# A change to a kernel

A Trainium2 kernel in Tile for eight cores. Each change is traced through the code before it is run; then its result is given, and at the end why.

## The inputs

From the reference program:

~~~python
D_MODEL = 1024
BATCH = 1
SEQ = 1024
DEPTH = 1
D_MIX = D_MODEL
HEAD_DIM = 128
GM_HEADS = 4
GM_WIDTH = GM_HEADS * HEAD_DIM
GM_CHUNK = 128
DN_HEADS = 4
DN_DK = 128
DN_DV = 128
DN_KEY = DN_HEADS * DN_DK
DN_VAL = DN_HEADS * DN_DV
DN_CHUNK = 64
CONV_W = 4
D_IN = 2 * GM_WIDTH + 2 * DN_KEY + 2 * DN_VAL + 2 * DN_HEADS
N_EXPERTS = 32
TOP_K = 4
D_FF = D_MODEL
SWIGLU_LIMIT = 7.0
SWIGLU_ALPHA = 1.702
MOE_BLOCK = 128
EPS = 1e-6
kernel_name = "hymba_gmlp_gdn_moe_layer"
_drawn_inputs = setup_float32
def setup_float32(seed: int = 0) -> dict:
    key = jax.random.key(0)
    ks = jax.random.split(key, 20)
    f32 = jnp.float32
    nrm = lambda k, shape, scale: jax.random.normal(k, shape, f32) * scale
    gain = lambda k, shape: 1.0 + 0.02 * jax.random.normal(k, shape, f32)
    dt = jnp.exp(jax.random.uniform(ks[8], (DEPTH, DN_HEADS), f32, np.log(1e-3), np.log(1e-1)))
    return {
        "x": nrm(ks[0], (BATCH, SEQ, D_MODEL), 1.0),
        "norm_mix_g": gain(ks[1], (DEPTH, D_MODEL)),
        "w_in": nrm(ks[2], (DEPTH, D_MODEL, D_IN), D_MODEL ** -0.5),
        "gm_norm_g": gain(ks[3], (DEPTH, GM_HEADS, HEAD_DIM)),
        "gm_ws": nrm(ks[4], (DEPTH, GM_HEADS, GM_CHUNK, GM_CHUNK), GM_CHUNK ** -0.5),
        "gm_bs": gain(ks[5], (DEPTH, GM_HEADS, GM_CHUNK)),
        "dn_conv_w": nrm(ks[6], (DEPTH, CONV_W, 3 * DN_KEY), CONV_W ** -0.5),
        "dn_a_log": jnp.log(jax.random.uniform(ks[7], (DEPTH, DN_HEADS), f32, 1.0, 16.0)),
        "dn_dt_bias": dt + jnp.log(-jnp.expm1(-dt)),
        "dn_norm_g": gain(ks[9], (DEPTH, DN_DV)),
        "w_out": nrm(ks[10], (DEPTH, D_MIX, D_MODEL), D_MIX ** -0.5),
        "norm_ffn_g": gain(ks[11], (DEPTH, D_MODEL)),
        "router_w": nrm(ks[12], (DEPTH, D_MODEL, N_EXPERTS), D_MODEL ** -0.5),
        "router_b": nrm(ks[13], (DEPTH, N_EXPERTS), 0.01),
        "exp_w_gu": nrm(ks[14], (DEPTH, N_EXPERTS, D_MODEL, 2 * D_FF), D_MODEL ** -0.5),
        "exp_b_gu": nrm(ks[15], (DEPTH, N_EXPERTS, 2 * D_FF), 0.01),
        "exp_w_down": nrm(ks[16], (DEPTH, N_EXPERTS, D_FF, D_MODEL), D_FF ** -0.5),
        "exp_b_down": nrm(ks[17], (DEPTH, N_EXPERTS, D_MODEL), 0.01),
        "final_norm_g": gain(ks[18], (D_MODEL,)),
    }
def setup_float32(seed=0):
    import zlib
    import numpy as np
    out = dict(_drawn_inputs(seed))
    spreads = {}
    factors = {'gm_norm_g': 2.924, 'exp_b_gu': 8.0, 'exp_b_down': 8.0, 'final_norm_g': 2.9}
    for name, (base, spread) in spreads.items():
        noise = np.random.default_rng([zlib.crc32(name.encode()), seed]).standard_normal(out[name].shape)
        drawn = base * np.exp(spread * noise) if base else spread * noise
        out[name] = __import__('jax').numpy.asarray(drawn.astype(out[name].dtype))
    for name, factor in factors.items():
        out[name] = (out[name] * factor).astype(out[name].dtype)
    return out
def setup_inputs():
    return {k: jnp.asarray(v).astype(jnp.bfloat16) for k, v in setup_float32(0).items()}
~~~

## The kernel

This version passes the check below. Parts that the changes do not touch are left out, as marked.

~~~python
import concourse.bass as bass
from concourse import mybir
from concourse.libnrt import PhysicalAddress, get_dma_mask_from_physical, logical_to_physical_core_id
F32 = mybir.dt.float32
BF = mybir.dt.bfloat16
U32 = mybir.dt.uint32
I32 = mybir.dt.int32
AF = mybir.ActivationFunctionType
OP = mybir.AluOpType
PSUM = bass.MemoryType.PSUM
GROUPS = [list(range(8))]
EPS = 1e-6
W = 256
NJ = W // 128
NEARLY = 4
NLATER = 4
TRASH = 1024
WARM = 16
def input_shard_spec():
    ax = ("core_a", "core_b", "hbm")
    return {
        "exp_w_gu": (None, ax, None, None),
        "exp_b_gu": (None, ax, None),
        "exp_w_down": (None, ax, None, None),
    }
def kernel(tc, ins, outs):
    nc = tc.nc
    out = outs[0]
    V, A, G, T, S = nc.vector, nc.scalar, nc.gpsimd, nc.tensor, nc.sync
    pid = nc.partition_id()
    head = pid // 2
    half = pid % 2
    chunk = half * 4 + head
    hn_all = nc.dram_tensor("hn_all", [1024, 1024], BF)
    partial = [nc.dram_tensor(f"partial{n}", [1024 + 256, 512], BF) for n in range(2)]
    const_cm = tc.tile_pool(name="const", bufs=1)
    const = const_cm.__enter__()
    wpool_cm = tc.tile_pool(name="wexp", bufs=4)
    wpool = wpool_cm.__enter__()
    ps_cm = tc.tile_pool(name="ps", bufs=1, space=PSUM)
    psp = ps_cm.__enter__()
    turn = [0]
    def bank(i, shape, dt=F32):
        return psp.tile(shape, dt, name=f"bank{i}", tag=f"bank{i}")
    def ps(shape, dt=F32):
        turn[0] = (turn[0] + 1) % 8
        return bank(turn[0], shape, dt)
    def cst(shape, dt, name):
        return const.tile(shape, dt, name=name, tag=name)
    tables = {"switch": None, "used": []}
    def nosync(first, then):
        tc.add_manual_dep(then.ins, first.ins.name,
                          mybir.DependencyInfo(mybir.DependencyClass.NoSync, mybir.DependencyReason.DATA),
                          reason="activation table")
    def sync(first, then):
        tc.add_manual_dep(then.ins, first.ins.name,
                          mybir.DependencyInfo(mybir.DependencyClass.Sync, mybir.DependencyReason.DATA), reason="order")
    def table(name):
        sw = A.preload_act_table_set(name)
        for u in tables["used"]:
            nosync(u, sw)
        if tables["switch"] is not None:
            nosync(tables["switch"], sw)
        tables["switch"], tables["used"] = sw, []
    def act_fn(*args, **kw):
        r_ = A.activation(*args, **kw)
        nosync(tables["switch"], r_)
        tables["used"].append(r_)
        return r_
    def rsqrt(out_, in_, n, by=None):
        G.tensor_scalar(out_, in_, n * EPS, None, OP.add)
        power(out_, out_)
        if by is not None:
            G.tensor_scalar(out_, out_, by, None, OP.mult)
    mhalf = cst([128, 4], F32, "mhalf")
    G.memset(mhalf[:], -0.5)
    def power(out_, in_):
        G.tensor_tensor(out_, in_, mhalf[:, 0:in_.shape[1]], OP.pow)
    x = ins["x"]
    w3 = ins["w_in"][0].rearrange("(k p) c -> p k c", p=128)
    S1 = tc.tile_pool(name="s1", bufs=1)
    cur = [S1.__enter__()]
    def sb(shape, dt, name, tag=None):
        return cur[0].tile(shape, dt, name=name, tag=tag or name)
    SE = tc.tile_pool(name="se", bufs=1, side="right")
    early = SE.__enter__()
    def se(shape, dt, name, tag=None):
        return early.tile(shape, dt, name=name, tag=tag or name)
    xt = se([128, 4, 1024], BF, "xt")
    rows = se([20, 128], BF, "rows")
    xh = se([4, 1024], BF, "xh")
    wab = se([128, 8, 8], BF, "wab")
    alog = sb([128, 4], BF, "alog")
    dtb = sb([128, 4], BF, "dtb")
    G.memset(xh[:], 0.0)
    for c in range(4):
        S.dma_start(xt[:, c, :], x[0, bass.ds(half * 512 + c * 128, 128), :])
    A.dma_start(rows[0:8, :], ins["norm_mix_g"][0].rearrange("(k p) -> k p", p=128))
    cwsrc = ins["dn_conv_w"][0]
    for i in (1, 0, 2):
        A.dma_start(rows[8 + 4 * i:12 + 4 * i, :], cwsrc[:, bass.ds(head * 128 + 512 * i, 128)])
    A.dma_start(xh[0:3, :], x[0, 509:512, :])
    table("natural_log_exp_and_others")
    G.dma_start(alog[:], ins["dn_a_log"][0:1, :].to_broadcast([128, 4]))
    G.dma_start(dtb[:], ins["dn_dt_bias"][0:1, :].to_broadcast([128, 4]))
    S.dma_start(wab[:], w3[:, :, 3072:3080])
    wqkv = se([128, 8, 3, 128], BF, "wqkv")
    for i in (1, 2, 0):
        S.dma_start(wqkv[:, :, i, :], w3[:, :, bass.ds(head * 128 + 1024 + 512 * i, 128)])
    wz = se([128, 8, 128], BF, "wz")
    S.dma_start(wz[:], w3[:, :, bass.ds(head * 128 + 2560, 128)])
    dng = se([128, 128], BF, "dng")
    S.dma_start(dng[:], ins["dn_norm_g"][0:1, :].to_broadcast([128, 128]))
    rows2 = se([12, 128], BF, "rows2")
    S.dma_start(rows2[0:4, :], ins["gm_bs"][0])
    S.dma_start(rows2[4:12, :], ins["norm_ffn_g"][0].rearrange("(k p) -> k p", p=128))
    wgm = se([128, 8, 1024], BF, "wgm")
    for k in range(0, 8, 4):
        S.dma_start(wgm[:, k:k + 4, :], w3[:, k:k + 4, 0:1024])
    ws = se([128, 4, 128], BF, "ws")
    S.dma_start(ws[:], ins["gm_ws"][0].rearrange("h t s -> t h s"))
    gmg = se([128, 512], BF, "gmg")
    S.dma_start(gmg[:], ins["gm_norm_g"].rearrange("o h c -> o (h c)").to_broadcast([128, 512]))
    wout = sb([128, 8, 1024], BF, "wout")
    wo3 = ins["w_out"][0].rearrange("(k p) c -> p k c", p=128)
    for k in range(0, 8, 4):
        S.dma_start(wout[:, k:k + 4, :], wo3[:, k:k + 4, :])
    xo = cst([128, 1024], BF, "xo")
    S.dma_start(xo[:], x[0, bass.ds(chunk * 128, 128), :])
    rw = cst([128, 8, 32], BF, "rw")
    S.dma_start(rw[:], ins["router_w"][0].rearrange("(k p) e -> p k e", p=128))
    rb = cst([128, 32], BF, "rb")
    S.dma_start(rb[:], ins["router_b"][0:1, :].to_broadcast([128, 32]))
    fg = cst([128, 1024], BF, "fg")
    S.dma_start(fg[:], ins["norm_ffn_g"][0:1, :].to_broadcast([128, 1024]))
# ... lines 136 to 139 left out
    fing = cst([128, 1024], BF, "fing")
    S.dma_start(fing[:], ins["final_norm_g"].rearrange("(o d) -> o d", o=1).to_broadcast([128, 1024]))
    wexp = [[None] * 3 for _ in range(4)]
    def expert_part(n):
        e, i = n // 3, n % 3
        if i < 2:
            return ins["exp_w_gu"][0, e].rearrange("(k p) c -> p k c", p=128)[:, :, i * 1024:(i + 1) * 1024]
        return ins["exp_w_down"][0, e].rearrange("(k p) c -> p k c", p=128)
    def load_expert_part(n, pool, after=None):
        wtile = pool.tile([128, 8, 1024], BF, name="wexp", tag="wexp")
        if after is not None:
            G.tensor_copy(wtile[:, 0:8:4, 0:1], after)
        for k in range(0, 8, 4):
            S.dma_start(wtile[:, k:k + 4, :], expert_part(n)[:, k:k + 4, :])
        wexp[n // 3][n % 3] = wtile
    for n in range(NEARLY):
        load_expert_part(n, wpool)
    ones_bf = cst([128, 128], BF, "ones_bf")
    V.memset(ones_bf[:], 1.0)
    lvl = sb([128, 7, 128], BF, "lvl")
    V.memset(lvl[:], -1.0)
    id_bf = cst([128, 128], BF, "id_bf")
    G.affine_select(out=id_bf[:], in_=ones_bf[:], pattern=[[-1, 128]], compare_op=OP.is_equal,
                    fill=0.0, base=0, channel_multiplier=1)
    flag = sb([128, 2], F32, "flag")
    fl_i = sb([128, 8], F32, "fl_i")
    G.iota(fl_i[:], pattern=[[1, 8]], base=0, channel_multiplier=0, allow_small_or_imprecise_dtypes=True)
    G.tensor_copy(flag[:, 0:1], fl_i[:, bass.ds(half, 1)])
    G.tensor_scalar(flag[:, 1:2], flag[:, 0:1], 32.0, None, OP.mult)
    tri = sb([128, 128], BF, "tri")
    gtx = sb([128, 128], BF, "gtx")
    ones_f = sb([128, 128], F32, "ones_f")
    id_f = cst([128, 128], F32, "id_f")
    G.affine_select(out=tri[:], in_=ones_bf[:], pattern=[[1, 128]], compare_op=OP.is_ge, fill=0.0,
                    base=0, channel_multiplier=-1)
    G.affine_select(out=gtx[:], in_=ones_bf[:], pattern=[[-1, 128]], compare_op=OP.is_ge, fill=0.0,
                    base=-1, channel_multiplier=1)
    pwarm = bank(7, [128, 512])
    for _ in range(WARM):
        T.matmul(pwarm[:], lhsT=ones_bf[:], rhs=lvl[:].rearrange("p l t -> p (l t)")[:, 0:512], start=True, stop=True)
    vecs = sb([128, 32], F32, "vecs")
    vecs_ps = bank(6, [128, 20], BF)
    T.transpose(vecs_ps[:], rows[:], id_bf[0:20, 0:20])
    V.tensor_copy(vecs[:, 0:20], vecs_ps[:])
    gmix, cw, bs, gffn = vecs[:, 0:8], vecs[:, 8:20], vecs[:, 20:24], vecs[:, 24:32]
    dg = se([128, 3, 4, 128], BF, "dg")
    def diagonals(i):
        for j in range(4):
            G.tensor_scalar(dg[:, i, j, :], id_bf[:], cw[:, 4 * i + j:4 * i + j + 1], None, OP.mult)
    ss = sb([128, 4], F32, "ss")
    sq = se([128, 2, 1024], BF, "sq")
    rr = sb([128, 4], F32, "rr")
    xT = se([128, 8, 516], BF, "xT")
    pt = [bank(i, [128, 2, 4, 128], BF) for i in range(4)]
    for c in range(4):
        if c % 2:
            V.scalar_tensor_tensor(sq[:, 1, :], xt[:, c, :], 1.0, xt[:, c, :], OP.mult, OP.mult, accum_out=ss[:, c:c + 1])
        else:
            A.activation(sq[:, 0, :], xt[:, c, :], AF.Square, accum_out=ss[:, c:c + 1])
        rsqrt(rr[:, c:c + 1], ss[:, c:c + 1], 1024)
        V.tensor_scalar(xt[:, c, :], xt[:, c, :], rr[:, c:c + 1], 32.0, OP.mult, OP.mult)
        for k in range(8):
            T.transpose(pt[k // 2][:, k % 2, c, :], xt[:, c, k * 128:(k + 1) * 128], id_bf[:])
        if c % 2:
            for k in range(8):
                to, fr = xT[:, k, c * 128 - 125:c * 128 + 131], pt[k // 2][:, k % 2, c - 1:c + 1, :].rearrange("p c t -> p (c t)")
                if k % 2:
                    A.activation(to, fr, AF.Copy, scale=gmix[:, k:k + 1])
                else:
                    V.tensor_scalar(to, fr, gmix[:, k:k + 1], None, OP.mult)
        if c == 0:
            pth = bank(6, [128, 8, 4], BF)
            for k in range(8):
                T.transpose(pth[:, k, :], xh[:, k * 128:(k + 1) * 128], id_bf[0:4, 0:4])
            hx = sb([128, 8, 4], F32, "hx")
            V.tensor_copy(hx[:], pth[:])
            hq = sb([128, 8, 4], F32, "hq")
            G.tensor_tensor(hq[:], hx[:], hx[:], OP.mult)
            hqs = sb([128, 4], F32, "hqs")
            V.tensor_reduce(out=hqs[:], in_=hq[:].rearrange("p k t -> p t k"), op=OP.add, axis=mybir.AxisListType.X)
            V.memset(ones_f[:], 1.0)
            pth2 = bank(6, [128, 4])
            T.matmul(pth2[:], lhsT=ones_f[:], rhs=hqs[:], start=True, stop=True)
            rrh = sb([128, 4], F32, "rrh")
            V.tensor_copy(rrh[:], pth2[:])
            rsqrt(rrh[:], rrh[:], 1024)
            G.tensor_scalar(rrh[:], rrh[:], flag[:, 1:2], None, OP.mult)
            G.tensor_tensor(hx[:], hx[:], gmix[:].unsqueeze(2).to_broadcast([128, 8, 4]), OP.mult)
            G.tensor_tensor(xT[:, :, 0:3], hx[:, :, 0:3], rrh[:, 0:3].unsqueeze(1).to_broadcast([128, 8, 3]), OP.mult)
            diagonals(1)
    aexp = sb([128, 4], F32, "aexp")
    act_fn(aexp[:], alog[:], AF.Exp)
    hv = sb([128, 2], F32, "hv")
    G.tensor_scalar(hv[:, 0:1], aexp[:, bass.ds(head, 1)], -1.0, None, OP.mult)
    G.tensor_copy(hv[:, 1:2], dtb[:, bass.ds(head, 1)])
    pab = bank(4, [128, 4, 8])
    for c in range(4):
        for k in range(8):
            T.matmul(pab[:, c, :], lhsT=xT[:, k, 3 + c * 128:131 + c * 128], rhs=wab[:, k, :], start=(k == 0), stop=(k == 7))
    sp = sb([128, 4], F32, "sp")
    sp2 = sb([128, 8], F32, "sp2")
# ... lines 241 to 270 left out
    dec = sb([128, 4, 128], F32, "dec")
# ... lines 272 to 288 left out
    def project(i, b0, b1):
        pp = [bank(b0, [128, 260]), bank(b1, [128, 256])]
        for h, (lo, hi) in enumerate(halves):
            for k in range(8):
                T.matmul(pp[h][:, 0:hi - lo], lhsT=wqkv[:, k, i, :], rhs=xT[:, k, lo:hi], start=(k == 0), stop=(k == 7))
            if h:
                V.tensor_copy(pre[:, i, lo:hi], pp[h][:, 0:hi - lo])
            else:
                A.activation(pre[:, i, lo:hi], pp[h][:, 0:hi - lo], AF.Copy)
    def convolve(i, pc, h):
        hs = slice(h * 256, (h + 1) * 256)
        for j in range(4):
            T.matmul(pc[:, hs], lhsT=dg[:, i, j, :], rhs=pre[:, i, h * 256 + j:h * 256 + j + 256], start=(j == 0), stop=(j == 3))
        return hs
    def squares(i, pn, h):
        hs = slice(h * 256, (h + 1) * 256)
        V.tensor_tensor(sqk[:, i, hs], act[:, i, hs], act[:, i, hs], OP.mult)
        for c in (2 * h, 2 * h + 1):
            T.matmul(pn[:, c:c + 1], lhsT=sqk[:, i, c * 128:(c + 1) * 128], rhs=ones_bf[:, 0:1], start=True, stop=True)
# ... lines 308 to 313 left out
    LT = sb([128, 4, 128], BF, "LT")
    for h in range(2):
# ... lines 316 to 319 left out
        for c in (2 * h, 2 * h + 1):
            T.matmul(pG[:, c, :], lhsT=kT[:, c * 128:(c + 1) * 128], rhs=kT[:, c * 128:(c + 1) * 128], start=True, stop=True)
        V.tensor_scalar(rden[:, c2], pn[:, c2], EPS, None, OP.add)
        V.reciprocal(dd[:, c2], rden[:, c2])
        V.tensor_tensor(dd[:, c2], dd[:, c2], beta[:, c2], OP.mult)
        for c in (2 * h, 2 * h + 1):
            V.scalar_tensor_tensor(LT[:, c, :], pG[:, c, :], dd[:, c:c + 1], dec[:, c, :], OP.mult, OP.mult)
    for li in range(7):
        s_ = 1 << li
        nb = 64 // s_
        v_ = lvl[:, li, :].rearrange("p (b f) -> p b f", f=2 * s_)
        G.affine_select(out=v_, in_=v_, pattern=[[-2 * s_, nb], [0, 2 * s_]], compare_op=OP.is_ge, fill=0.0,
                        base=-s_, channel_multiplier=1)
        G.affine_select(out=v_, in_=v_, pattern=[[2 * s_, nb], [0, 2 * s_]], compare_op=OP.is_ge, fill=0.0,
                        base=2 * s_ - 1, channel_multiplier=-1)
        G.affine_select(out=v_, in_=v_, pattern=[[0, nb], [-1, 2 * s_]], compare_op=OP.is_ge, fill=0.0,
                        base=s_ - 1, channel_multiplier=0)
    DD = [[sb([128, 2, 2, 128], BF, f"DD{g2}{i}") for i in range(2)] for g2 in range(2)]
    Tn = [sb([128, 2, 128], BF, f"Tn{g2}") for g2 in range(2)]
    idb = id_bf[:].unsqueeze(1).to_broadcast([128, 2, 128])
    for li in range(7):
        a_, b_ = li % 2, (li + 1) % 2
        for g2 in range(2):
            D, Dn = DD[g2][a_], DD[g2][b_]
            p_t = bank(g2, [128, 2, 128])
            for c in range(2):
                T.matmul(p_t[:, c, :], lhsT=LT[:, 2 * g2 + c, :], rhs=D[:, 0, c, :] if li else id_bf[:], start=True, stop=True)
            V.tensor_tensor(Tn[g2][:], p_t[:], lvl[:, li, :].unsqueeze(1).to_broadcast([128, 2, 128]), OP.mult)
            pD = bank(2 + g2, [128, 2, 2, 128])
            if li == 0:
                V.tensor_tensor(Dn[:, 0], Tn[g2][:], idb, OP.add)
            elif li < 6:
                for c in range(2):
                    T.matmul(pD[:, 0, c, :], lhsT=id_bf[:], rhs=D[:, 0, c, :], start=True, stop=False)
                    T.matmul(pD[:, 0, c, :], lhsT=D[:, 1, c, :], rhs=Tn[g2][:, c, :], start=False, stop=True)
                A.activation(Dn[:, 0], pD[:, 0], AF.Copy)
            for c in range(2):
                Dt = D[:, 1, c, :] if li else id_bf[:]
                T.matmul(pD[:, 1, c, :], lhsT=id_bf[:], rhs=Dt, start=True, stop=False)
                T.matmul(pD[:, 1, c, :], lhsT=Tn[g2][:, c, :], rhs=Dt, start=False, stop=True)
            A.activation(Dn[:, 1], pD[:, 1], AF.Copy)
    diagonals(2)
    diagonals(0)
    rk = sb([128, 4], F32, "rk")
    nk = sb([128, 4], F32, "nk")
    sc = sb([128, 8], F32, "sc")
    power(rk[:], rden[:])
    G.tensor_tensor(nk[:], rden[:], rk[:], OP.mult)
    G.tensor_tensor(sc[:, 0:4], beta[:], rk[:], OP.mult)
    G.tensor_tensor(sc[:, 4:8], rk[:], eg[:, 8:12], OP.mult)
    decm = sb([128, 4, 128], F32, "decm")
    G.tensor_tensor(decm[:], dec[:], tri[:].unsqueeze(1).to_broadcast([128, 4, 128]), OP.mult)
    rhs = sb([128, 4, 256], BF, "rhs")
    ak = sb([128, 4, 256], BF, "ak")
    pk = bank(5, [128, 4, 128], BF)
    for c in range(4):
        T.transpose(pk[:, c, :], kT[:, c * 128:(c + 1) * 128], id_bf[:])
    for c in range(4):
        V.tensor_scalar(rhs[:, c, 0:128], pk[:, c, :], eg[:, c:c + 1], None, OP.mult)
# ... lines 379 to 407 left out
    G.tensor_scalar(dngf[:], dng[:], 128.0 ** 0.5, None, OP.mult)
    G.tensor_tensor(zg[:], zg[:], dngf[:].unsqueeze(1).to_broadcast([128, 4, 128]), OP.mult)
    pnq = bank(4, [128, 4])
    for h in range(2):
# ... lines 412 to 414 left out
    V.tensor_scalar(sig[:], pnq[:], EPS, 128.0, OP.add, OP.mult)
    power(sig[:], sig[:])
    mixT = sb([128, 8, 128], BF, "mixT")
    rwf = sb([128, 8, 32], F32, "rwf")
    gst = {}
    def gmlp():
        xTo = se([128, 8, 128], BF, "xTo")
        G.tensor_copy(xTo[:], xT[:, :, bass.ds(head * 128 + 3, 128)])
        gb = se([128, 8, 512], BF, "gb", "xt")
        gu_, gv_, gsq, vn = (gb[:, i, :] for i in range(4))
        wsT = gb[:, 4, :].rearrange("p (h t) -> p h t", t=128)
        table("gelu_and_others")
        pv = bank(7, [128, 512])
        for k in range(8):
            T.matmul(pv[:], lhsT=xTo[:, k, :], rhs=wgm[:, k, 512:1024], start=(k == 0), stop=(k == 7))
        act_fn(gv_, pv[:], AF.Gelu)
        pu = bank(5, [128, 512])
        for k in range(8):
            T.matmul(pu[:], lhsT=xTo[:, k, :], rhs=wgm[:, k, 0:512], start=(k == 0), stop=(k == 7))
        act_fn(gu_, pu[:], AF.Gelu)
        gss = sb([128, 4], F32, "gss")
        G.tensor_tensor(gsq, gv_, gv_, OP.mult)
        V.tensor_reduce(out=gss[:], in_=gsq.rearrange("p (h c) -> p h c", c=128), op=OP.add, axis=mybir.AxisListType.X)
        table("exp_and_others")
        rsqrt(gss[:], gss[:], 128, 128.0 ** 0.5)
        for h in range(4):
            hs = slice(h * 128, (h + 1) * 128)
            V.scalar_tensor_tensor(vn[:, hs], gv_[:, hs], gss[:, h:h + 1], gmg[:, hs], OP.mult, OP.mult)
        vecs2_ps = bank(0, [128, 12], BF)
        T.transpose(vecs2_ps[:], rows2[:], id_bf[0:12, 0:12])
        V.tensor_copy(vecs[:, 20:32], vecs2_ps[:])
        pw = bank(4, [128, 4, 128], BF)
        for h in range(4):
            T.transpose(pw[:, h, :], ws[:, h, :], id_bf[:])
        V.tensor_tensor(wsT, pw[:], tri[:].unsqueeze(1).to_broadcast([128, 4, 128]), OP.mult)
        G.tensor_tensor(rwf[:], rw[:], gffn[:].unsqueeze(2).to_broadcast([128, 8, 32]), OP.mult)
        gst.update(gb=gb, vn=vn, wsT=wsT, gu=gu_)
# ... lines 452 to 470 left out
    wu = sb([128, 4, 256], BF, "wu")
    Q = sb([128, 4, 128], BF, "Q")
    MT = sb([128, 4, 128], BF, "MT")
# ... lines 474 to 495 left out
    R = sb([128, 4, 128], BF, "R", "LT")
# ... lines 497 to 516 left out
    for c in range(4):
        A.activation(osq[:, c, :], po[:, c, :], AF.Square, scale=sig[:, c:c + 1], accum_out=oss[:, c:c + 1])
    rsqrt(oss[:], oss[:], 128)
    G.tensor_tensor(oss[:], oss[:], sig2[:], OP.mult)
    snd = sb([128, 4, 2, 128], BF, "snd", "rhs")
    for c in range(4):
        V.scalar_tensor_tensor(snd[:, c, :, :], po[:, c, :].unsqueeze(1).to_broadcast([128, 2, 128]), oss[:, c:c + 1],
                               zg[:, c, :].unsqueeze(1).to_broadcast([128, 2, 128]), OP.mult, OP.mult)
    rcv = sb([128, 8, 128], BF, "rcv", "qd")
    with tc.collective(replica_groups=GROUPS, shared_outs=[rcv[:]], sems=1) as cc:
# ... lines 527 to 530 left out
    gmlp_tail()
    SE.__exit__(None, None, None)
    wpool2_cm = tc.tile_pool(name="wexp2", bufs=NLATER, reuse_waits="tile", side="right")
    wpool2 = wpool2_cm.__enter__()
    for n in range(NEARLY, NEARLY + NLATER - 1):
        load_expert_part(n, wpool2)
    ph1 = [bank(4 + n, [128, 512]) for n in range(2)]
    for n in range(2):
        for k in range(4):
            T.matmul(ph1[n][:], lhsT=mixT[:, k, :], rhs=wout[:, k, n * 512:(n + 1) * 512], start=(k == 0), stop=False)
    mixb = sb([128, 4, 128], BF, "mixb", "MT")
    V.tensor_copy(mixb[:].unsqueeze(2), rcv[:].rearrange("p (h a) f -> p h a f", a=2)[:, :, bass.ds(half, 1), :])
    zero = sb([128, 4, 128], BF, "zero", "wu")
    G.tensor_scalar(zero[:], mixb[:], 0.0, None, OP.mult)
    for n in range(2):
        S.dma_start(partial[n][:, :].rearrange("(c p) f -> p c f", p=128),
                    zero[:].rearrange("p h f -> p (h f)").unsqueeze(1).to_broadcast([128, 10, 512]))
    pm2 = ps([128, 4, 128], BF)
    for h in range(4):
        T.transpose(pm2[:, h, :], mixb[:, h, :], id_bf[:])
    V.tensor_copy(mixT[:, 4:8, :], pm2[:])
    h1 = cst([128, 1024], F32, "h1")
    hs2 = cst([128, 2], F32, "hs2")
    hss = cst([128, 1], F32, "hss")
    hsq = sb([128, 1024], BF, "hsq", "dec")
    hT = sb([128, 8, 128], F32, "hT", "hT")
    for n in range(2):
        for k in range(4, 8):
            T.matmul(ph1[n][:], lhsT=mixT[:, k, :], rhs=wout[:, k, n * 512:(n + 1) * 512], start=False, stop=(k == 7))
    for n in range(2):
        ns = slice(n * 512, (n + 1) * 512)
        V.tensor_tensor(h1[:, ns], ph1[n][:], xo[:, ns], OP.add)
        A.activation(hsq[:, ns], h1[:, ns], AF.Square, accum_out=hs2[:, n:n + 1])
        pht = ps([128, 4, 128])
        for k in range(4):
            T.transpose(pht[:, k, :], h1[:, (4 * n + k) * 128:(4 * n + k + 1) * 128], id_f[:])
        A.activation(hT[:, 4 * n:4 * n + 4, :], pht[:], AF.Copy)
    V.tensor_tensor(hss[:], hs2[:, 0:1], hs2[:, 1:2], OP.add)
    rsqrt(hss[:], hss[:], 1024, 32.0)
    hn = sb([128, 1024], BF, "hn", "decm")
    V.scalar_tensor_tensor(hn[:], h1[:], hss[:], fg[:], OP.mult, OP.mult)
    plg = ps([128, 32])
    for k in range(8):
        T.matmul(plg[:], lhsT=hT[:, k, :], rhs=rwf[:, k, :], start=(k == 0), stop=(k == 7))
    lg = sb([128, 32], F32, "lg")
    V.scalar_tensor_tensor(lg[:], plg[:], hss[:], rb[:], OP.mult, OP.add)
    m8 = sb([128, 8], F32, "m8")
    V.max(out=m8[:], in_=lg[:])
# ... lines 579 to 582 left out
    V.match_replace(out=rest[:], in_to_replace=m8[:], in_values=lg[:], imm_value=-3.0e38)
# ... lines 584 to 588 left out
    den = sb([128, 1], F32, "den")
    V.scalar_tensor_tensor(exm[:], ex[:], 1.0, msk[:], OP.mult, OP.mult, accum_out=den[:])
    g_all = cst([128, 8, 32], F32, "g_all")
    with tc.collective(replica_groups=GROUPS, shared_outs=[hn_all[:, :], g_all[:]], sems=2) as cc:
        r1, r2 = cc.sems
        i2 = cc.remote_dma_broadcast_einops(g_all[:], exm[:], remote_sem=r2, repeat="R p f -> S p R f")
        i1 = cc.remote_dma_broadcast_einops(hn_all[:, :], hn[:], remote_sem=r1, repeat="R p f -> S (R p) f")
        cc.wait_inc(r2, i2, acquire=[g_all[:]])
        cc.wait_inc(r1, i1, acquire=[hn_all[:, :]])
# ... lines 598 to 600 left out
    pgt = ps([32, 128])
    T.transpose(pgt[:], gate[:], id_f[:])
    gT = cst([32, 128], BF, "gT")
    A.activation(gT[:], pgt[:], AF.Copy)
    S1.__exit__(None, None, None)
    turn[0] = 7
    M0 = tc.tile_pool(name="route", bufs=1, reuse_waits="tile")
    mcur = [M0.__enter__()]
    def mb(shape, dt, name):
        return mcur[0].tile(shape, dt, name=name, tag=name)
    glx = mb([128, 8, 4], F32, "glx")
    glg = mb([128, 8, 4], F32, "glg")
    dinv = mb([128, 8], F32, "dinv")
    V.tensor_copy(glx[:], g_all[:, :, bass.ds(pid * 4, 4)])
    iow = mb([128, 128], F32, "iow")
    G.iota(iow[:], pattern=[[1, 128]], base=0, channel_multiplier=0, allow_small_or_imprecise_dtypes=True)
    iow_b = mb([128, 128], BF, "iow_b")
    G.tensor_copy(iow_b[:], iow[:])
    pio = mb([128, 1], F32, "pio")
    G.iota(pio[:], pattern=[[0, 1]], base=0, channel_multiplier=1, allow_small_or_imprecise_dtypes=True)
    pio_t = mb([128, NJ], F32, "pio_t")
    for j in range(NJ):
# ... lines 623 to 628 left out
    G.affine_select(out=ustr[:], in_=ones_bf[:], pattern=[[1, 128]], compare_op=OP.is_ge, fill=0.0,
                    base=-1, channel_multiplier=-1)
    mk = mb([128, 8, 4], BF, "mk")
    V.tensor_scalar(mk[:], glx[:], 0.0, None, OP.is_gt)
    V.tensor_reduce(out=dinv[:], in_=g_all[:], op=OP.add, axis=mybir.AxisListType.X)
# ... lines 634 to 646 left out
    RR = mb([128, 8, 4, NJ, 4], BF, "RR")
# ... lines 648 to 659 left out
    M1 = tc.tile_pool(name="moe", bufs=1, reuse_waits="tile")
    mp = M1.__enter__()
    mcur[0] = mp
    M2 = tc.tile_pool(name="moe2", bufs=2, reuse_waits="tile")
    mp2 = M2.__enter__()
    P = mb([128, 8, 4, 128], BF, "P")
    sl = mb([128, 4, NJ, 4], F32, "sl")
    idf = mb([128, 4, NJ, 2], F32, "idf")
    idx = mb([128, 4, NJ, 2], I32, "idx")
    hg = mb([128, 4, NJ], F32, "hg")
    tr = mb([128, 4, NJ], F32, "tr")
    def route(e):
        psl = ps([128, NJ, 4])
        for t in range(8):
            V.tensor_scalar(P[:, t, e, :], iow_b[:], pos[:, t, e:e + 1], None, OP.is_equal)
            T.matmul(psl[:], lhsT=P[:, t, e, :], rhs=RR[:, t, e], start=(t == 0), stop=(t == 7))
        V.tensor_copy(sl[:, e], psl[:])
        V.scalar_tensor_tensor(idf[:, e, :, 0], sl[:, e, :, 1], 128.0, sl[:, e, :, 0], OP.mult, OP.add)
        V.tensor_scalar(tr[:, e], sl[:, e, :, 2], -1.0, 1.0, OP.mult, OP.add)
        V.tensor_tensor(tr[:, e], tr[:, e], pio_t[:], OP.mult)
        V.tensor_tensor(idf[:, e, :, 1], tr[:, e], idf[:, e, :, 0], OP.add)
        V.tensor_copy(idx[:, e], idf[:, e])
        return V.tensor_scalar(hg[:, e], sl[:, e, :, 3], 1.0 / 1.702, None, OP.mult)
# ... lines 683 to 693 left out
    def gather(e):
        for j in range(NJ):
            Xg[e, j] = mp2.tile([128, 1024], BF, name="Xg", tag="Xg", bufs=4)
            G.indirect_dma_start(out=Xg[e, j][:], out_offset=None, in_=hn_all[:, :],
                                 in_offset=bass.IndirectOffsetOnAxis(ap=idx[:, e, j, 0:1].bitcast(U32), axis=0))
    def turn_in(e):
        XT[e] = mp2.tile([128, 8, W], BF, name="XT", tag="XT")
        for j in range(NJ):
            px = ps([128, 8, 128], BF)
            for k in range(8):
                T.transpose(px[:, k, :], Xg[e, j][:, k * 128:(k + 1) * 128], id_bf[:])
            V.tensor_copy(XT[e][:, 0:4, j * 128:(j + 1) * 128], px[:, 0:4, :])
            A.activation(XT[e][:, 4:8, j * 128:(j + 1) * 128], px[:, 4:8, :], AF.Copy)
    def gate_up(e, m):
        if m == 0:
# ... lines 709 to 711 left out
            HT[e] = mp2.tile([128, 8, W], BF, name="HT", tag="HT")
# ... lines 713 to 717 left out
        g_, u_, s_ = gb_[m % 3], ub_[m % 3], sb_[m % 3]
# ... lines 719 to 724 left out
    def product(e, m):
        V.tensor_tensor(HT[e][:, m, :], ub_[m % 3][:], sb_[m % 3][:], OP.mult)
    def down(e, m):
        py = ps([128, W])
        for k in range(8):
            T.matmul(sh(T, py[:], e), lhsT=wexp[e][2][:, k, m * 128:(m + 1) * 128], rhs=sh(T, HT[e][:, k, :], e),
                     start=(k == 0), stop=(k == 7))
        A.activation(sh(A, yT[:, m, :], e), sh(A, py[:], e), AF.Copy)
    def turn_out(e, n):
        for j in range(NJ):
# ... lines 735 to 737 left out
            ysb = mp2.tile([128, 512], BF, name="ysb", tag="ysb", bufs=4)
# ... lines 739 to 746 left out
    def further_rounds():
        F1 = tc.tile_pool(name="over", bufs=1)
        fp = F1.__enter__()
        F2 = tc.tile_pool(name="over2", bufs=2)
        fq = F2.__enter__()
        def fb(shape, dt, name):
            return fp.tile(shape, dt, name="o_" + name, tag=name)
# ... lines 754 to 772 left out
        XTo = mp2.tile([128, 8, 256], BF, name="XT", tag="XT")
        HTo = mp2.tile([128, 8, 256], BF, name="HT", tag="HT")
        go, uo, so = gb_[0], ub_[0], sb_[0]
        with tc.For_i(0, 4) as e:
            rounds = nc.values_load(nri[0:1, bass.ds(e, 1)], min_val=1, max_val=1024 // W)
            with tc.For_i(1, rounds) as _:
# ... lines 779 to 795 left out
                for j in range(NJ):
                    xg = fq.tile([128, 1024], BF, name="o_xg", tag="xg")
# ... lines 798 to 803 left out
                with tc.For_i(0, 8) as m:
                    pgu = ps([128, 2, W])
                    for i in range(2):
                        wt = fq.tile([128, 8, 1, 128], BF, name="o_wt", tag="wt")
# ... lines 808 to 814 left out
                with tc.For_i(0, 8) as m:
                    wt = fq.tile([128, 8, 1, 128], BF, name="o_wt", tag="wt")
                    S.dma_start(wt[:], ins["exp_w_down"][0].rearrange("e (k p) c -> p k e c", p=128)[:, :, bass.ds(e, 1), bass.ds(m * 128, 128)])
                    py = ps([128, W])
                    for k in range(8):
                        T.matmul(py[:], lhsT=wt[:, k, 0, :], rhs=HTo[:, k, 0:W], start=(k == 0), stop=(k == 7))
                    A.activation(yT[:, bass.ds(m, 1), 0:W].rearrange("p a f -> p (a f)"), py[:], AF.Copy)
                for n in range(2):
                    for j in range(NJ):
                        pt = ps([128, 4, 128], BF)
                        for k in range(4):
                            T.transpose(pt[:, k, :], yT[:, 4 * n + k, j * 128:(j + 1) * 128], id_bf[:])
                        yo = fq.tile([128, 512], BF, name="o_y", tag="y")
                        V.tensor_scalar(yo[:], pt[:].rearrange("p k f -> p (k f)"), hgo[:, j:j + 1], None, OP.mult)
                        G.indirect_dma_start(out=partial[n][:, :], out_offset=bass.IndirectOffsetOnAxis(ap=idxo[:, 1, j:j + 1].bitcast(U32), axis=0),
                                             in_=yo[:], in_offset=None, compute_op=OP.add)
        F2.__exit__(None, None, None)
        F1.__exit__(None, None, None)
    route(0)
    gather(0)
    last = route(1)
    gather(1)
    over = mb([128, 1], F32, "over")
    overi = mb([128, 1], I32, "overi")
    V.tensor_reduce(out=over[:], in_=cnt[:], op=OP.max, axis=mybir.AxisListType.X)
    nosync(last, V.tensor_copy(overi[:], over[:]))
    most = nc.values_load(overi[0:1, 0:1], min_val=0, max_val=1024)
    with tc.If(most > W):
# ... lines 843 to 847 left out
    for e in range(4):
        for m in range(8):
# ... lines 850 to 855 left out
            if e == 0 and m in (1, 3):
                route(2 + m // 2)
                if m == 1:
                    load_expert_part(NEARLY + NLATER - 1, wpool2, after=P[:, 0:2, 2, 0:1])
        for n in {0: (8, 9), 1: (10, 11)}.get(e, ()):
            load_expert_part(n, wpool)
        if e < 3:
            turn_in(e + 1)
        if e < 2:
            gather(e + 2)
        if e == 3:
            pieces = wpool.tile([128, 2, 8, 512], BF, name="pieces", tag="wexp")
            done = tc.collective(replica_groups=GROUPS, shared_outs=[pieces[:]], sems=2)
            cc = done.__enter__()
        for m in range(8):
            down(e, m)
# ... lines 872 to 883 left out
    f_all = wpool.tile([128, 8, 1024], BF, name="wexp", tag="wexp")
    V.memset(f_all[:], 0.0)
    fin = wpool.tile([128, 4096], F32, name="fin", tag="wexp")
# ... lines 887 to 939 left out
~~~

## The check

Each version is built for the chip and then run in the instruction-level simulator with its race detector on. The run must end, and the outputs must be finite and agree with the reference within bounds. A version can fail by a data race, a semaphore race, a deadlock, NaN or inf, wrong values, a read of memory that it has not written, or a refusal by the build. The simulator fills memory that was never written with NaN and refuses most reads of bytes that still belong to an earlier tile. Tile gives a tile its slot at its first write; tiles of one tag take their slots in the order in which the code first writes them, while other ready work may be reordered; a deadlock over slots is found when the kernel is built. The race detector takes semaphore waits and drains, with what follows from them, as order. Queue order serves between TensorE's matmuls and transposes, except in the row-tile case below; on another engine it does not order a compute instruction's write after an earlier compute instruction's read, whatever the distance. It also counts as data races, when nothing orders them, two engines on one PSUM bank and 32-partition quadrant, reads included; two matmuls from different row tiles of one tiling mode into one bank and quadrant; and two Pool instructions in which different Q7 cores both read or both write the same 16 partitions, the cores being counted from each operand's start partition. A wait on an engine's compute instruction covers its earlier compute instructions. Most reads of SBUF or PSUM bytes last written under another tensor's name are refused, padding included.

## Change 1, to the kernel above

~~~diff
--- before.py
+++ after.py
@@ -12,8 +12,8 @@
 EPS = 1e-6
 W = 256
 NJ = W // 128
-NEARLY = 4
-NLATER = 4
+NEARLY = 5
+NLATER = 3
 TRASH = 1024
 WARM = 16
 def input_shard_spec():
@@ -35,7 +35,7 @@
     partial = [nc.dram_tensor(f"partial{n}", [1024 + 256, 512], BF) for n in range(2)]
     const_cm = tc.tile_pool(name="const", bufs=1)
     const = const_cm.__enter__()
-    wpool_cm = tc.tile_pool(name="wexp", bufs=4)
+    wpool_cm = tc.tile_pool(name="wexp", bufs=5)
     wpool = wpool_cm.__enter__()
     ps_cm = tc.tile_pool(name="ps", bufs=1, space=PSUM)
     psp = ps_cm.__enter__()
@@ -69,19 +69,21 @@
         return r_
     def rsqrt(out_, in_, n, by=None):
         G.tensor_scalar(out_, in_, n * EPS, None, OP.add)
-        power(out_, out_)
+        r_ = power(out_, out_)
         if by is not None:
-            G.tensor_scalar(out_, out_, by, None, OP.mult)
+            r_ = G.tensor_scalar(out_, out_, by, None, OP.mult)
+        return r_
     mhalf = cst([128, 4], F32, "mhalf")
     G.memset(mhalf[:], -0.5)
     def power(out_, in_):
-        G.tensor_tensor(out_, in_, mhalf[:, 0:in_.shape[1]], OP.pow)
+        return G.tensor_tensor(out_, in_, mhalf[:, 0:in_.shape[1]], OP.pow)
     x = ins["x"]
     w3 = ins["w_in"][0].rearrange("(k p) c -> p k c", p=128)
     S1 = tc.tile_pool(name="s1", bufs=1)
     cur = [S1.__enter__()]
-    def sb(shape, dt, name, tag=None):
-        return cur[0].tile(shape, dt, name=name, tag=tag or name)
+    def sb(shape, dt, name, tag=None, pool=None):
+        return (pool or cur[0]).tile(shape, dt, name=name, tag=tag or name)
+    mixers = cur[0]
     SE = tc.tile_pool(name="se", bufs=1, side="right")
     early = SE.__enter__()
     def se(shape, dt, name, tag=None):
@@ -92,6 +94,7 @@
     wab = se([128, 8, 8], BF, "wab")
     alog = sb([128, 4], BF, "alog")
     dtb = sb([128, 4], BF, "dtb")
+    wgm = se([128, 8, 1024], BF, "wgm")
     G.memset(xh[:], 0.0)
     for c in range(4):
         S.dma_start(xt[:, c, :], x[0, bass.ds(half * 512 + c * 128, 128), :])
@@ -114,7 +117,81 @@
     rows2 = se([12, 128], BF, "rows2")
     S.dma_start(rows2[0:4, :], ins["gm_bs"][0])
     S.dma_start(rows2[4:12, :], ins["norm_ffn_g"][0].rearrange("(k p) -> k p", p=128))
-    wgm = se([128, 8, 1024], BF, "wgm")
+    ones_bf = cst([128, 128], BF, "ones_bf")
+    V.memset(ones_bf[:], 1.0)
+    lvl = sb([128, 7, 128], BF, "lvl")
+    V.memset(lvl[:], -1.0)
+    id_bf = cst([128, 128], BF, "id_bf")
+    G.affine_select(out=id_bf[:], in_=ones_bf[:], pattern=[[-1, 128]], compare_op=OP.is_equal,
+                    fill=0.0, base=0, channel_multiplier=1)
+    flag = sb([128, 2], F32, "flag")
+    fl_i = sb([128, 8], F32, "fl_i")
+    G.iota(fl_i[:], pattern=[[1, 8]], base=0, channel_multiplier=0, allow_small_or_imprecise_dtypes=True)
+    G.tensor_copy(flag[:, 0:1], fl_i[:, bass.ds(half, 1)])
+    G.tensor_scalar(flag[:, 1:2], flag[:, 0:1], 32.0, None, OP.mult)
+    tri = sb([128, 128], BF, "tri")
+    gtx = sb([128, 128], BF, "gtx")
+    ones_f = sb([128, 128], F32, "ones_f")
+    id_f = cst([128, 128], F32, "id_f")
+    G.affine_select(out=tri[:], in_=ones_bf[:], pattern=[[1, 128]], compare_op=OP.is_ge, fill=0.0,
+                    base=0, channel_multiplier=-1)
+    G.affine_select(out=gtx[:], in_=ones_bf[:], pattern=[[-1, 128]], compare_op=OP.is_ge, fill=0.0,
+                    base=-1, channel_multiplier=1)
+    pwarm = bank(7, [128, 512])
+    for _ in range(WARM):
+        T.matmul(pwarm[:], lhsT=ones_bf[:], rhs=lvl[:].rearrange("p l t -> p (l t)")[:, 0:512], start=True, stop=True)
+    vecs = sb([128, 32], F32, "vecs")
+    vecs_ps = bank(6, [128, 20], BF)
+    T.transpose(vecs_ps[:], rows[:], id_bf[0:20, 0:20])
+    V.tensor_copy(vecs[:, 0:20], vecs_ps[:])
+    gmix, cw, bs, gffn = vecs[:, 0:8], vecs[:, 8:20], vecs[:, 20:24], vecs[:, 24:32]
+    dg = se([128, 3, 4, 128], BF, "dg")
+    def diagonals(i):
+        for j in range(4):
+            d_ = G.tensor_scalar(dg[:, i, j, :], id_bf[:], cw[:, 4 * i + j:4 * i + j + 1], None, OP.mult)
+            if i != 1:
+                nosync(ready, d_)
+    ss = sb([128, 4], F32, "ss")
+    sq = wgm[:, 0:2, :]
+    rr = sb([128, 4], F32, "rr")
+    xT = se([128, 8, 516], BF, "xT")
+    pt = [bank(i, [128, 2, 4, 128], BF) for i in range(4)]
+    for c in range(4):
+        if c % 2:
+            V.scalar_tensor_tensor(sq[:, 1, :], xt[:, c, :], 1.0, xt[:, c, :], OP.mult, OP.mult, accum_out=ss[:, c:c + 1])
+        else:
+            A.activation(sq[:, 0, :], xt[:, c, :], AF.Square, accum_out=ss[:, c:c + 1])
+        ready = rsqrt(rr[:, c:c + 1], ss[:, c:c + 1], 1024)
+        V.tensor_scalar(xt[:, c, :], xt[:, c, :], rr[:, c:c + 1], 32.0, OP.mult, OP.mult)
+        for k in range(8):
+            T.transpose(pt[k // 2][:, k % 2, c, :], xt[:, c, k * 128:(k + 1) * 128], id_bf[:])
+        if c % 2:
+            for k in range(8):
+                to, fr = xT[:, k, c * 128 - 125:c * 128 + 131], pt[k // 2][:, k % 2, c - 1:c + 1, :].rearrange("p c t -> p (c t)")
+                if k % 2:
+                    A.activation(to, fr, AF.Copy, scale=gmix[:, k:k + 1])
+                else:
+                    V.tensor_scalar(to, fr, gmix[:, k:k + 1], None, OP.mult)
+        if c == 0:
+            pth = bank(6, [128, 8, 4], BF)
+            for k in range(8):
+                T.transpose(pth[:, k, :], xh[:, k * 128:(k + 1) * 128], id_bf[0:4, 0:4])
+            hx = sb([128, 8, 4], F32, "hx")
+            V.tensor_copy(hx[:], pth[:])
+            hq = sb([128, 8, 4], F32, "hq")
+            G.tensor_tensor(hq[:], hx[:], hx[:], OP.mult)
+            hqs = sb([128, 4], F32, "hqs")
+            V.tensor_reduce(out=hqs[:], in_=hq[:].rearrange("p k t -> p t k"), op=OP.add, axis=mybir.AxisListType.X)
+            V.memset(ones_f[:], 1.0)
+            pth2 = bank(6, [128, 4])
+            T.matmul(pth2[:], lhsT=ones_f[:], rhs=hqs[:], start=True, stop=True)
+            rrh = sb([128, 4], F32, "rrh")
+            V.tensor_copy(rrh[:], pth2[:])
+            rsqrt(rrh[:], rrh[:], 1024)
+            G.tensor_scalar(rrh[:], rrh[:], flag[:, 1:2], None, OP.mult)
+            G.tensor_tensor(hx[:], hx[:], gmix[:].unsqueeze(2).to_broadcast([128, 8, 4]), OP.mult)
+            G.tensor_tensor(xT[:, :, 0:3], hx[:, :, 0:3], rrh[:, 0:3].unsqueeze(1).to_broadcast([128, 8, 3]), OP.mult)
+            diagonals(1)
     for k in range(0, 8, 4):
         S.dma_start(wgm[:, k:k + 4, :], w3[:, k:k + 4, 0:1024])
     ws = se([128, 4, 128], BF, "ws")
@@ -154,79 +231,6 @@
         wexp[n // 3][n % 3] = wtile
     for n in range(NEARLY):
         load_expert_part(n, wpool)
-    ones_bf = cst([128, 128], BF, "ones_bf")
-    V.memset(ones_bf[:], 1.0)
-    lvl = sb([128, 7, 128], BF, "lvl")
-    V.memset(lvl[:], -1.0)
-    id_bf = cst([128, 128], BF, "id_bf")
-    G.affine_select(out=id_bf[:], in_=ones_bf[:], pattern=[[-1, 128]], compare_op=OP.is_equal,
-                    fill=0.0, base=0, channel_multiplier=1)
-    flag = sb([128, 2], F32, "flag")
-    fl_i = sb([128, 8], F32, "fl_i")
-    G.iota(fl_i[:], pattern=[[1, 8]], base=0, channel_multiplier=0, allow_small_or_imprecise_dtypes=True)
-    G.tensor_copy(flag[:, 0:1], fl_i[:, bass.ds(half, 1)])
-    G.tensor_scalar(flag[:, 1:2], flag[:, 0:1], 32.0, None, OP.mult)
-    tri = sb([128, 128], BF, "tri")
-    gtx = sb([128, 128], BF, "gtx")
-    ones_f = sb([128, 128], F32, "ones_f")
-    id_f = cst([128, 128], F32, "id_f")
-    G.affine_select(out=tri[:], in_=ones_bf[:], pattern=[[1, 128]], compare_op=OP.is_ge, fill=0.0,
-                    base=0, channel_multiplier=-1)
-    G.affine_select(out=gtx[:], in_=ones_bf[:], pattern=[[-1, 128]], compare_op=OP.is_ge, fill=0.0,
-                    base=-1, channel_multiplier=1)
-    pwarm = bank(7, [128, 512])
-    for _ in range(WARM):
-        T.matmul(pwarm[:], lhsT=ones_bf[:], rhs=lvl[:].rearrange("p l t -> p (l t)")[:, 0:512], start=True, stop=True)
-    vecs = sb([128, 32], F32, "vecs")
-    vecs_ps = bank(6, [128, 20], BF)
-    T.transpose(vecs_ps[:], rows[:], id_bf[0:20, 0:20])
-    V.tensor_copy(vecs[:, 0:20], vecs_ps[:])
-    gmix, cw, bs, gffn = vecs[:, 0:8], vecs[:, 8:20], vecs[:, 20:24], vecs[:, 24:32]
-    dg = se([128, 3, 4, 128], BF, "dg")
-    def diagonals(i):
-        for j in range(4):
-            G.tensor_scalar(dg[:, i, j, :], id_bf[:], cw[:, 4 * i + j:4 * i + j + 1], None, OP.mult)
-    ss = sb([128, 4], F32, "ss")
-    sq = se([128, 2, 1024], BF, "sq")
-    rr = sb([128, 4], F32, "rr")
-    xT = se([128, 8, 516], BF, "xT")
-    pt = [bank(i, [128, 2, 4, 128], BF) for i in range(4)]
-    for c in range(4):
-        if c % 2:
-            V.scalar_tensor_tensor(sq[:, 1, :], xt[:, c, :], 1.0, xt[:, c, :], OP.mult, OP.mult, accum_out=ss[:, c:c + 1])
-        else:
-            A.activation(sq[:, 0, :], xt[:, c, :], AF.Square, accum_out=ss[:, c:c + 1])
-        rsqrt(rr[:, c:c + 1], ss[:, c:c + 1], 1024)
-        V.tensor_scalar(xt[:, c, :], xt[:, c, :], rr[:, c:c + 1], 32.0, OP.mult, OP.mult)
-        for k in range(8):
-            T.transpose(pt[k // 2][:, k % 2, c, :], xt[:, c, k * 128:(k + 1) * 128], id_bf[:])
-        if c % 2:
-            for k in range(8):
-                to, fr = xT[:, k, c * 128 - 125:c * 128 + 131], pt[k // 2][:, k % 2, c - 1:c + 1, :].rearrange("p c t -> p (c t)")
-                if k % 2:
-                    A.activation(to, fr, AF.Copy, scale=gmix[:, k:k + 1])
-                else:
-                    V.tensor_scalar(to, fr, gmix[:, k:k + 1], None, OP.mult)
-        if c == 0:
-            pth = bank(6, [128, 8, 4], BF)
-            for k in range(8):
-                T.transpose(pth[:, k, :], xh[:, k * 128:(k + 1) * 128], id_bf[0:4, 0:4])
-            hx = sb([128, 8, 4], F32, "hx")
-            V.tensor_copy(hx[:], pth[:])
-            hq = sb([128, 8, 4], F32, "hq")
-            G.tensor_tensor(hq[:], hx[:], hx[:], OP.mult)
-            hqs = sb([128, 4], F32, "hqs")
-            V.tensor_reduce(out=hqs[:], in_=hq[:].rearrange("p k t -> p t k"), op=OP.add, axis=mybir.AxisListType.X)
-            V.memset(ones_f[:], 1.0)
-            pth2 = bank(6, [128, 4])
-            T.matmul(pth2[:], lhsT=ones_f[:], rhs=hqs[:], start=True, stop=True)
-            rrh = sb([128, 4], F32, "rrh")
-            V.tensor_copy(rrh[:], pth2[:])
-            rsqrt(rrh[:], rrh[:], 1024)
-            G.tensor_scalar(rrh[:], rrh[:], flag[:, 1:2], None, OP.mult)
-            G.tensor_tensor(hx[:], hx[:], gmix[:].unsqueeze(2).to_broadcast([128, 8, 4]), OP.mult)
-            G.tensor_tensor(xT[:, :, 0:3], hx[:, :, 0:3], rrh[:, 0:3].unsqueeze(1).to_broadcast([128, 8, 3]), OP.mult)
-            diagonals(1)
     aexp = sb([128, 4], F32, "aexp")
     act_fn(aexp[:], alog[:], AF.Exp)
     hv = sb([128, 2], F32, "hv")
@@ -324,12 +328,14 @@
         V.tensor_tensor(dd[:, c2], dd[:, c2], beta[:, c2], OP.mult)
         for c in (2 * h, 2 * h + 1):
             V.scalar_tensor_tensor(LT[:, c, :], pG[:, c, :], dd[:, c:c + 1], dec[:, c, :], OP.mult, OP.mult)
+    diagonals(2)
+    diagonals(0)
     for li in range(7):
         s_ = 1 << li
         nb = 64 // s_
         v_ = lvl[:, li, :].rearrange("p (b f) -> p b f", f=2 * s_)
-        G.affine_select(out=v_, in_=v_, pattern=[[-2 * s_, nb], [0, 2 * s_]], compare_op=OP.is_ge, fill=0.0,
-                        base=-s_, channel_multiplier=1)
+        nosync(ready, G.affine_select(out=v_, in_=v_, pattern=[[-2 * s_, nb], [0, 2 * s_]], compare_op=OP.is_ge, fill=0.0,
+                                      base=-s_, channel_multiplier=1))
         G.affine_select(out=v_, in_=v_, pattern=[[2 * s_, nb], [0, 2 * s_]], compare_op=OP.is_ge, fill=0.0,
                         base=2 * s_ - 1, channel_multiplier=-1)
         G.affine_select(out=v_, in_=v_, pattern=[[0, nb], [-1, 2 * s_]], compare_op=OP.is_ge, fill=0.0,
@@ -358,8 +364,6 @@
                 T.matmul(pD[:, 1, c, :], lhsT=id_bf[:], rhs=Dt, start=True, stop=False)
                 T.matmul(pD[:, 1, c, :], lhsT=Tn[g2][:, c, :], rhs=Dt, start=False, stop=True)
             A.activation(Dn[:, 1], pD[:, 1], AF.Copy)
-    diagonals(2)
-    diagonals(0)
     rk = sb([128, 4], F32, "rk")
     nk = sb([128, 4], F32, "nk")
     sc = sb([128, 8], F32, "sc")
@@ -418,9 +422,9 @@
     rwf = sb([128, 8, 32], F32, "rwf")
     gst = {}
     def gmlp():
-        xTo = se([128, 8, 128], BF, "xTo")
-        G.tensor_copy(xTo[:], xT[:, :, bass.ds(head * 128 + 3, 128)])
         gb = se([128, 8, 512], BF, "gb", "xt")
+        xTo = gb[:, 6:8, :].rearrange("p a (k t) -> p (a k) t", t=128)
+        G.tensor_copy(xTo, xT[:, :, bass.ds(head * 128 + 3, 128)])
         gu_, gv_, gsq, vn = (gb[:, i, :] for i in range(4))
         wsT = gb[:, 4, :].rearrange("p (h t) -> p h t", t=128)
         table("gelu_and_others")
@@ -532,15 +536,16 @@
     SE.__exit__(None, None, None)
     wpool2_cm = tc.tile_pool(name="wexp2", bufs=NLATER, reuse_waits="tile", side="right")
     wpool2 = wpool2_cm.__enter__()
-    for n in range(NEARLY, NEARLY + NLATER - 1):
-        load_expert_part(n, wpool2)
+    SG = tc.tile_pool(name="sg", bufs=1, reuse_waits="tile", side="right")
+    cur[0] = SG.__enter__()
     ph1 = [bank(4 + n, [128, 512]) for n in range(2)]
     for n in range(2):
         for k in range(4):
             T.matmul(ph1[n][:], lhsT=mixT[:, k, :], rhs=wout[:, k, n * 512:(n + 1) * 512], start=(k == 0), stop=False)
-    mixb = sb([128, 4, 128], BF, "mixb", "MT")
+    mixb = sb([128, 4, 128], BF, "mixb", "MT", mixers)
     V.tensor_copy(mixb[:].unsqueeze(2), rcv[:].rearrange("p (h a) f -> p h a f", a=2)[:, :, bass.ds(half, 1), :])
-    zero = sb([128, 4, 128], BF, "zero", "wu")
+    load_expert_part(NEARLY, wpool2, after=mixb[:, 0:2, 0:1])
+    zero = sb([128, 4, 128], BF, "zero", "wu", mixers)
     G.tensor_scalar(zero[:], mixb[:], 0.0, None, OP.mult)
     for n in range(2):
         S.dma_start(partial[n][:, :].rearrange("(c p) f -> p c f", p=128),
@@ -552,8 +557,8 @@
     h1 = cst([128, 1024], F32, "h1")
     hs2 = cst([128, 2], F32, "hs2")
     hss = cst([128, 1], F32, "hss")
-    hsq = sb([128, 1024], BF, "hsq", "dec")
-    hT = sb([128, 8, 128], F32, "hT", "hT")
+    hsq = sb([128, 1024], BF, "hsq", "dec", mixers)
+    hT = sb([128, 8, 128], F32, "hT")
     for n in range(2):
         for k in range(4, 8):
             T.matmul(ph1[n][:], lhsT=mixT[:, k, :], rhs=wout[:, k, n * 512:(n + 1) * 512], start=False, stop=(k == 7))
@@ -567,7 +572,7 @@
         A.activation(hT[:, 4 * n:4 * n + 4, :], pht[:], AF.Copy)
     V.tensor_tensor(hss[:], hs2[:, 0:1], hs2[:, 1:2], OP.add)
     rsqrt(hss[:], hss[:], 1024, 32.0)
-    hn = sb([128, 1024], BF, "hn", "decm")
+    hn = sb([128, 1024], BF, "hn", "decm", mixers)
     V.scalar_tensor_tensor(hn[:], h1[:], hss[:], fg[:], OP.mult, OP.mult)
     plg = ps([128, 32])
     for k in range(8):
@@ -602,6 +607,7 @@
     T.transpose(pgt[:], gate[:], id_f[:])
     gT = cst([32, 128], BF, "gT")
     A.activation(gT[:], pgt[:], AF.Copy)
+    SG.__exit__(None, None, None)
     S1.__exit__(None, None, None)
     turn[0] = 7
     M0 = tc.tile_pool(name="route", bufs=1, reuse_waits="tile")
@@ -832,6 +838,7 @@
         F1.__exit__(None, None, None)
     route(0)
     gather(0)
+    load_expert_part(NEARLY + 1, wpool2, after=idx[:, 0:2, 0, 0:1].bitcast(F32))
     last = route(1)
     gather(1)
     over = mb([128, 1], F32, "over")
@@ -856,7 +863,7 @@
             if e == 0 and m in (1, 3):
                 route(2 + m // 2)
                 if m == 1:
-                    load_expert_part(NEARLY + NLATER - 1, wpool2, after=P[:, 0:2, 2, 0:1])
+                    load_expert_part(NEARLY + 2, wpool2, after=P[:, 0:2, 2, 0:1])
         for n in {0: (8, 9), 1: (10, 11)}.get(e, ()):
             load_expert_part(n, wpool)
         if e < 3:
~~~

### Trace

1. Diff in order.
 - Constants: NEARLY 5, NLATER 3; pool `wexp` goes from 4 to 5 bufs of 16 KiB per partition.
 - `rsqrt` and `power` return their last instruction. `sb` gains `pool`; `mixers` names the S1 pool.
 - `wgm` is declared earlier. The constants, warm-up, `vecs` and x-normalising block move ahead of the `wgm` loads. `sq` becomes `wgm[:, 0:2, :]`; `ready` holds the last rsqrt.
 - `diagonals(2)` and `diagonals(0)` move before the level masks; NoSync edges from `ready` are added to them and to the first mask select.
 - `xTo` becomes a view of `gb[:, 6:8, :]`.
 - A pool `sg` opens on the right. mixb, zero, hsq and hn stay in `mixers`; hT and later `sb` tiles go to `sg`.
 - Part 5 is loaded after `mixb`, part 6 between `gather(0)` and `route(1)` with `after=idx[:, 0:2, 0, 0:1].bitcast(F32)`, part 7 inside e == 0.
 - `sg` exits before S1.

2. Slots of tag `wexp` in `wpool`, five of them. Parts 0..4 take slots 0..4. After e = 0, parts 8 and 9 take the slots of parts 0 and 1, which are expert 0's two gate/up halves. After e = 1, parts 10 and 11 take those of part 2 (expert 0's down) and part 3 (expert 1's first half). `pieces` at e == 3 takes the slot of part 4, expert 1's second half. `f_all` and `fin` then follow parts 8 and 9, expert 2's down and expert 3's first half. Each predecessor's last use in the printed loop precedes the new tile's first write in code order, so no slot cycle shows. `wpool2` holds parts 5, 6, 7 in three slots with no reuse. Parts 5 (expert 1 down), 6 and 7 (expert 2) are read only in e = 1 and e = 2.

3. `sq` inside `wgm`: does the square scratch clobber weights? `A.activation(sq[:, 0, :], ...)` and `V.scalar_tensor_tensor(sq[:, 1, :], ...)` for c = 0..3 now come before `S.dma_start(wgm[:, k:k + 4, :], ...)`. The DMA with k = 0 covers rows 0 and 1 of `wgm` and is a later write of the same tile, so a tracked write-after-write dependency makes it wait. All eight rows come from DMA before gmlp's matmuls read them. Sound.

4. Moved names: who writes before the first read? `ones_bf`, `lvl` and `id_bf` are written in the moved block ahead of the warm-up and the transposes. `rows[0:20]` is loaded on the A queue above the block. `xt`, `xh` and `rows` precede it as well. `flag` and `fl_i` move in their old order. `gmix` and `cw` are views of `vecs[:, 0:20]`, copied before `diagonals(1)`. Nothing in the block reads `fg`, `rw`, `wout` or the expert tiles that it now precedes. PSUM banks 0 to 3, 6 and 7 are used in the same order as before.

5. `nosync(ready, d_)`: is `ready` bound, and can the edge close a cycle? `diagonals(1)` runs at c == 0 and skips the edge through `if i != 1`. The later calls find `ready` from c = 3. That rsqrt needs `ss`, not `dg` nor the masked `lvl`, so nothing leads back. `power` now returns the Pool instruction, which gives `ready.ins` a value. The edges run forward in the code.

6. `xTo` view: `gb[:, 6:8, :].rearrange("p a (k t) -> p (a k) t", t=128)` gives 2 × 4 = 8 by 128, contiguous, matching `xT[:, :, bass.ds(...)]` of [128, 8, 128]. The printed lines use `gb` rows 0..3 and 4, so rows 6 and 7 do not collide. `gmlp_tail` receives `gb` but is partly left out; its writes to the bytes of the view, if any, would be ordered after the matmuls that read the view.

7. Pool `sg`: is stack order kept? `wpool2` then `sg` open on the right after SE exits; `sg` exits before S1, which is on the left. hT, `lg`, `m8`, `den` are written before they are read. mixb, hsq and hn name `mixers`, so tags `MT`, `dec` and `decm` still share the S1 slots. The space total cannot be formed, because many tiles are left out. In the early phase `wexp` adds 16 KiB while `sq` (4 KiB), `xTo` (2 KiB) and hT (4 KiB) leave. Later the left gains 16 KiB and `wpool2` loses 16 KiB. Not decidable as a refusal from these lines.

8. Part 5: `after=mixb[:, 0:2, 0:1]` has shape [128, 2, 1], and `wtile[:, 0:8:4, 0:1]` picks k = 0 and 4: [128, 2, 1]. `V.tensor_copy(mixb[:].unsqueeze(2), rcv...)` stands directly above and writes all four heads. Both read rows were written under `mixb`. SBUF operands on Pool, legal.

9. Part 7: `P[:, 0:2, 2, 0:1]`. P is [128, 8, 4, 128], so dimension 1 is the token block t and the 2 is the expert. `route(2)` is called in the line before (m = 1: 2 + 0 = 2) and its loop writes t = 0..7 of expert 2. Both values exist.

10. Part 6: does `idx[:, 0:2, 0, 0:1]` exist at that point? idx is `mb([128, 4, NJ, 2], I32, "idx")`. Dimension 1 has size 4 and is indexed by `V.tensor_copy(idx[:, e], idf[:, e])`, so it is the expert, not the row block. The slice 0:2 therefore names idx[:, 0, 0, 0] and idx[:, 1, 0, 0]. One expert's row of NJ × 2 = 4 int32 is 16 bytes, so the reads are at bytes 0..3 and 16..19 of each partition.
 Code order: `route(0)` writes idx[:, 0], bytes 0..15. `gather(0)` reads bytes 0..3 and 8..11. Then the new load runs `G.tensor_copy(wtile[:, 0:8:4, 0:1], after)`. Only after that does `last = route(1)` write bytes 16..31. The second value is read before its writer.

11. Could scheduling rescue it? The dependency is recorded in code order, so route(1)'s write of idx[:, 1] is a write after that read and has to wait for it. Reordering cannot put the write first. Could an earlier line fill idx? The printed lines after its `mb` call contain no memset of it, and `route` writes one expert at a time. Lines 683 to 693 are left out and are not guessed at. Bytes 16..19 belong to pool `moe`, opened after S1's exit, so they are either never written or were last written under another tile's name. The check refuses both kinds of read.

12. Does it matter that DMA overwrites the copied value? Part 6's two DMAs do rewrite all of `wtile`, so any junk in columns k = 0 and 4 vanishes and values would be unaffected. The read itself is still the offence. The bitcast to F32 changes no address. A NaN, if the fill were read, would be in a scratch element, behind the refused read.

13. Weighing. Steps 2 to 9 close with no failure, apart from space, which cannot be summed. Step 10 is certain on every schedule: the Pool copy ahead of part 6 takes idx of expert 1, whose only printed writer comes later. The forecast is a refused read of unwritten or foreign bytes, during that copy.

Verdict before the run: it reads memory that it has not written, or goes out of bounds (chance of passing: 4 in 100).

### Result

The version read memory that it had not written, or went out of bounds.

~~~text
concourse.bass_interp.WorkerFailure: Worker process crashed during simulation: 3 (exit code 1), 4 (exit code 1), 6 (exit code 1), 7 (exit code 1), 8 (exit code 1)
Worker 3 raised RuntimeError: Attempt to read data for sbuf tensor idx_1209 (id: 142) accessed memory that's potentially conflicting with
- wout_295 (line 85, id: 38)
(The other workers' errors are in this exception's `raised`, and on stderr.)
~~~

## Trying a fix

Step 10 found it. The message's `idx_1209` (id 142) is the `idx` that part 6's `after=` copy reads. Its expert 1 bytes, 16 to 19, are unwritten before `route(1)` and still belong to `wout_295` (line 85, id 38). The repair reads expert 0's two entries instead.

~~~diff
--- before.py
+++ after.py
@@ -839,5 +839,5 @@
     route(0)
     gather(0)
-    load_expert_part(NEARLY + 1, wpool2, after=idx[:, 0:2, 0, 0:1].bitcast(F32))
+    load_expert_part(NEARLY + 1, wpool2, after=idx[:, 0, 0:2, 0:1].bitcast(F32))
     last = route(1)
     gather(1)
~~~

`idx[:, 0, 0:2, 0:1]` keeps the shape [128, 2, 1] and reads bytes 0..3 and 8..11, both written by `V.tensor_copy(idx[:, e], idf[:, e])` in `route(0)`. The load stays where the change put it, no tile or space total changes, and `route(1)` no longer waits for this read. What remains is a later fault that the stopped run never reached, in the reused `wexp` slots or in left-out lines. A pass is likely. Chance of passing: 86 in 100.

The patched version passed the check.

The run confirms that with `idx[:, 0, 0:2, 0:1]` the refused read is gone and that no later fault that the check can find stood behind it; the patched version was not run on a chip. The patch cures the fault: part 6's copy now takes only values that `route(0)` has written. It gives up nothing of the change, since the load keeps its place and still waits for expert 0's routing. The copies ahead of parts 5 and 7 need no mending.

## Why change 1 failed

The rule that decides is the check's: most reads of SBUF or PSUM bytes last written under another tensor's name are refused, this copy's among them. Before the change, part 6 was loaded with no `after=` copy, so nothing read `idx` there. In the failing code, two DMAs rewrite the whole `wtile` after the copy, so a chip would only move junk that is overwritten; by the code, only the checker objects (not run).

The trace in hindsight. Step 10 decided the case, and step 11 closed off reordering and foresaw bytes of another tile. False: step 2, "After e = 0, parts 8 and 9" and "After e = 1, parts 10 and 11": the loads stand inside passes e = 0 and e = 1, before their `down` loops; the slots named are right. The run settles the space doubt of step 7, since the build produced a program and simulation began. Step 11 left lines 683 to 693 unseen; the message shows that they did not fill those bytes. Step 6 is also wrong that `gmlp_tail` is partly left out: only its call is printed and none of its body, so its use of `gb` was not seen; the patched version, which leaves it the same, shows that it is harmless to the check.

To carry over. When a load is delayed by a small copy from a producer's tile, check that every element of the slice, dimension by dimension, is written by a call above that line; here a slice 0:2 over the expert dimension took in an expert not yet routed.
